# A change to a kernel

A Trainium2 kernel in raw Bass. Each change is traced through the code before it is run; then its result is given, and at the end why.

## The inputs

From the reference program:

~~~python
D_MODEL = 1024
BATCH = 1
SEQ = 512
DEPTH = 2
CTX_LEN = 256
GRID_W = 64
EPS = 1e-6
FOURIER_GROUPS = 4
FOURIER_GD = 64
FOURIER_W = FOURIER_GROUPS * FOURIER_GD
ATT_HEADS = 8
ATT_KV_HEADS = 2
ATT_GROUP = ATT_HEADS // ATT_KV_HEADS
HEAD_DIM = 64
ATT_W = ATT_HEADS * HEAD_DIM
ATT_KV_W = ATT_KV_HEADS * HEAD_DIM
HG_HEADS = 4
HG_DK = 64
HG_DV = 64
HG_W = HG_HEADS * HG_DK
MIX_W = FOURIER_W + ATT_W + HG_W
OFF_FOURIER = 0
OFF_Q = OFF_FOURIER + FOURIER_W
OFF_K = OFF_Q + ATT_W
OFF_V = OFF_K + ATT_KV_W
OFF_FF = OFF_V + ATT_KV_W
OFF_FB = OFF_FF + HG_W
OFF_I = OFF_FB + HG_W
OFF_HQ = OFF_I + HG_W
OFF_G = OFF_HQ + HG_W
PROJ_W = OFF_G + HG_W
D_FF = -(-8 * D_MODEL // (3 * 256)) * 256
ROPE_THETA = 10000.0
Q_BLOCK = 128
HG_CHUNK = 64
N_EVEN = (DEPTH + 1) // 2
N_ODD = DEPTH // 2
D_FF_2 = 2816
NORM_EPS = 1e-6
ATTN_HEADS = 8
ATTN_WIDTH = ATTN_HEADS * HEAD_DIM
ROT_DIM = HEAD_DIM // 4
ROPE_THETA_2 = 500000.0
MOBA_BLOCK = 256
MOBA_TOPK = 3
MOBA_Q_CHUNK = 32
def setup_inputs(seed=0):
    out = dict(first_inputs(seed))
    for name, value in second_inputs(seed + 1).items():
        if name != "x":
            out[name + "_2"] = value
    return out
def setup_inputs(seed=0):
    import zlib
    import numpy as np
    out = dict(_drawn_inputs(seed))
    spreads = {}
    factors = {'q_norm': 8.0,
     'k_norm': 8.0,
     'hg_norm': 4.688,
     'lru_gate_a_b_2': 39.458,
     'lru_gate_x_b_2': 8.0}
    for name, (base, spread) in spreads.items():
        noise = np.random.default_rng([zlib.crc32(name.encode()), seed]).standard_normal(out[name].shape)
        drawn = base * np.exp(spread * noise) if base else spread * noise
        out[name] = __import__('jax').numpy.asarray(drawn.astype(out[name].dtype))
    for name, factor in factors.items():
        out[name] = (out[name] * factor).astype(out[name].dtype)
    return out
~~~

## The kernel

This version passes the check below. Parts that the changes do not touch are left out, as marked.

~~~python
from contextlib import ExitStack
import numpy as np
import concourse.bass as bass
from concourse import mybir
F32 = mybir.dt.float32
F32R = mybir.dt.float32r
U8 = mybir.dt.uint8
ALU = mybir.AluOpType
ACT = mybir.ActivationFunctionType
AX_X = mybir.AxisListType.X
P = 128
D = 1024
NC = D // P
SEQ, CTX = 512, 256
TOK = SEQ + CTX
BANK = 512
DEPTH = 2
HD = 64
DFF = 2816
GROUPS = [8, 8, 6]
PANEL = NC * 2 * P
EPS = 1e-6
MOD = 6 * NC
SH_A, SC_A, G_A, SH_F, SC_F, G_F = (NC * j for j in range(6))
UF, UQ, UK, UV, UFF, UFB, UI, UHQ, UG, UN = 0, 2, 6, 7, 8, 10, 12, 14, 16, 18
# ... lines 26 to 38 left out
COL, NCOL = column_map()
class Ticket:
    def __init__(self, sem, c, k=0, i=None):
        self.sem, self.c, self.k, self.i = sem, c, k, i
    def value(self):
        return self.i * self.k + self.c if self.k else self.c
    def at(self, step):
        return Ticket(self.sem, self.c + self.k * step)
class Carry:
    def __init__(self, book):
        self.t, self.stamp = [], None
        book.carries.append(self)
        self.book = book
    def set(self, *t):
        self.t, self.stamp = list(t), self.book.loop
    def add(self, *t):
        if self.stamp is not self.book.loop:
            self.t = []
        self.t, self.stamp = self.t + list(t), self.book.loop
# ... lines 58 to 71 stand in the diff
        final = {c: list(c.t) for c in self.carries if c.stamp is loop}
        for c, t, stamp in before:
# ... lines 74 to 86 stand in the diff
            for e in self.engines:
                e.flush()
        self.loop = None
        for c in self.carries:
            if c.stamp is loop:
# ... lines 92 to 98 stand in the diff
        self.book, self.e, self.sem, self.n, self.known, self.near = book, engine, sem, 0, {}, {}
        self.pending = []
        book.engines.append(self)
    def do(self, op, *args, inc=True, sem=None, **kw):
        if not self.book.dry:
            self.flush(op.__name__ in ("activation", "copy_predicated"))
            ins = op(*args, **kw)
            if sem is not None:
                ins.then_inc(sem, 1)
            elif inc:
                ins.then_inc(self.sem, 1)
        if sem is not None or not inc:
            return None
        self.n += 1
# ... lines 113 to 119 stand in the diff
        for t in tickets:
            if t is None:
                continue
            seen = self.near.get(t.sem) if t.k else self.known.get(t.sem)
            if t.k and (seen is None or seen[0] is not self.book.loop or seen[1] < t.c) or \
                    not t.k and (seen is None or seen < t.c):
                self.pending.append(t)
                if t.k:
                    self.near[t.sem] = (self.book.loop, t.c)
                else:
                    self.known[t.sem] = t.c
    def flush(self, fence=False):
        for t in self.pending:
            self.e.wait_ge(t.sem, t.value())
        if fence and any(t.k for t in self.pending):
            self.e.nop(nofuse=True)
        self.pending = []
    def take(self, carry):
        loop = self.book.loop
        if loop is None or carry.stamp is loop:
            self.wait(*carry.t)
        elif self.book.dry:
            loop["guards"].append((self, carry))
        elif carry in loop["final"]:
            self.wait(*[Ticket(t.sem, t.c - loop["per"][t.sem], loop["per"][t.sem], loop["i"])
                        if t.sem in loop["per"] else t for t in loop["final"][carry]])
        else:
            self.wait(*carry.t)
def ds(start, n):
    return slice(start, start + n) if isinstance(start, int) else bass.ds(start, n)
MARKS = []
def program(nc, xT, cvec, cols, panels, ada_panels, w_four, lru_gates, mats, rope1, rope2, dft_x, dft_c, masks,
# ... lines 152 to 155 left out
    with stack:
        def sb(name, shape, dt=F32, scope=stack):
            return scope.enter_context(nc.sbuf_tensor(name, shape, dt))
        def semaphore(name):
            return stack.enter_context(nc.semaphore(name))
        book = Book(nc)
        T = Engine(book, nc.tensor, semaphore("tensor_done"))
        A = Engine(book, nc.scalar, semaphore("scalar_done"))
        V = Engine(book, nc.vector, semaphore("vector_done"))
        G = Engine(book, nc.gpsimd, semaphore("gpsimd_done"))
        SP = nc.sync
# ... lines 167 to 173 stand in the diff
        WL = [sb(f"WL{s}", [P, NC, 2 * P], F32R) for s in range(2)]
        C = sb("C", [P, NCOL])
# ... lines 176 to 186 stand in the diff
        def load(eng, *pairs):
            sem = semaphore(f"load_{loads[0]}")
            loads[0] += 1
            eng.flush()
            for dst, src in pairs:
                eng.e.dma_start(dst, src).then_inc(sem, 16)
            return Ticket(sem, 16 * len(pairs))
        def col(name, j=0, n=1):
            return C[:, ds(COL[name] + j, n)]
        def everyone(*engines):
            return [Ticket(e.sem, e.n) for e in (engines or (T, A, V, G))]
        for s in range(2):
            SP.dma_start(raw[:, s, :], panels[s]).then_inc(raw_in[s], 16)
        with nc.sync.Fori(1, n_panels // 2) as i:
            for s in range(2):
                SP.wait_ge(low_done, i * 2 + (s - 1))
# ... lines 203 to 208 stand in the diff
        def split(offset=0):
            n = split_n[0] + offset
            loop = book.loop
            k, i = (1, loop["i"]) if loop else (0, None)
            s = n % 2
            A.wait(Ticket(raw_in[s], 16 * (n // 2 + 1), 16 * k, i))
            A.take(used[s])
            A.do(ac.activation, WH[s].rearrange("p k n -> p (k n)"), raw[:, s, :], ACT.Copy, sem=high_done)
# ... lines 217 to 223 stand in the diff
            k2, i = (2, loop["i"]) if loop else (0, None)
            if not last:
# ... lines 226 to 231 stand in the diff
                    T.take(bank[2 + j])
                for k in range(nk):
                    T.wait(*ready(k))
                    for q, (w, x) in enumerate(((WH, XH), (WH, XL), (WL, XH))):
                        st, sp = k == 0 and q == 0, k == nk - 1 and q == 2
                        lhsT = w[s][:, k, j * P:(j + 1) * P]
                        t = T.do(te.matmul, PS[:, j, :], lhsT, x[:, k, 0:SEQ], start=st, stop=sp, inc=sp and not ctx)
                        if ctx:
                            t = T.do(te.matmul, PS[:, 2 + j, 0:CTX], lhsT, x[:, k, SEQ:TOK], start=st, stop=sp,
                                     inc=sp)
                bank[j].set(t)
                if ctx:
                    bank[2 + j].set(t)
# ... lines 245 to 251 stand in the diff
                    panel(u, nk, rhs, ready, ctx, epilogue, first + u, False)
# ... lines 253 to 260 stand in the diff
                panel(0, nk, rhs, ready, ctx, epilogue, first + 2 * pairs + u, final and u == left - 1)
# ... lines 262 to 290 stand in the diff
            return t
        def normed(XH, XL, ctx, gain, shift, free):
# ... lines 293 to 316 left out
        def split_chunks(XH, XL, src, n, ctx, src_ready, free):
            tickets = []
            N = TOK if ctx else SEQ
# ... lines 320 to 324 left out
            for c in range(n):
                t = A.do(ac.activation, XH[:, c, 0:N], src(c)[:, 0:N], ACT.Copy)
                V.wait(t)
# ... lines 328 to 371 stand in the diff
                XL = sb(f"XL_{tag}", [P, NC, N], F32R, scope)
                HH = sb(f"HH_{tag}", [P, NC, N], F32R, scope)
# ... lines 374 to 380 stand in the diff
                for g, nk in enumerate(GROUPS):
                    mark(" gu")
                    hid = Carry(book)
                    def gate_up(c, j, t, hid=hid):
# ... lines 385 to 400 left out
                        ta = A.do(ac.activation, HH[:, ds(m, 1), :], GA[0][:, :].unsqueeze(1), ACT.Copy)
                        V.wait(ta)
                        tv = V.do(ve.tensor_tensor, HL[:, ds(m, 1), :], GA[0][:, :].unsqueeze(1),
                                  HH[:, ds(m, 1), :].bitcast(F32), ALU.subtract)
                        c_GA.set(tv)
                        hid.set(tv)
# ... lines 407 to 413 stand in the diff
                    mark(" down")
                    gemm(NC // 2, nk, (HH, HL), ready_h, ctx, lambda c, j, t, g=g: down(c, g, j, t),
                         final=final and g == len(GROUPS) - 1)
# ... lines 417 to 431 stand in the diff
                for a, b, q in spans(ctx):
                    t = V.do(ve.scalar_tensor_tensor, X[:, ds(c, 1), a:b], PS[:, ds(2 * q + j, 1), 0:b - a],
# ... lines 434 to 439 stand in the diff
            A.wait(*src_t)
            A.take(c_SQ[0])
            t = A.do(ac.activation, SQ[0][:, 0:N], src, ACT.Square)
# ... lines 443 to 454 left out
        def rope(dst, src, N, tab, direct, rotate, t_src, t_dst):
# ... lines 456 to 477 left out
            V.wait(t2)
# ... lines 479 to 486 left out
        def attend(scope, tag, dest, n_chunks, prep, tiles, K, Vt, v_half, groups, t_kv, t_mask,
                   mask):
            QR = sb(f"QR_{tag}", [P, TOK], F32, scope)
            PB = [sb(f"PB{s}_{tag}", [P, TOK], F32, scope) for s in range(2)]
            PT = [sb(f"PT{s}_{tag}", [P, TOK], F32, scope) for s in range(2)]
            OT = [sb(f"OT{s}_{tag}", [P, P], F32, scope) for s in range(2)]
# ... lines 493 to 499 stand in the diff
            for grp in range(groups):
                kv_of = (lambda c: grp) if groups > 1 else (lambda c: c)
                def body(i, grp=grp):
# ... lines 503 to 537 left out
                    def turn(x, t_exp):
# ... lines 539 to 552 left out
                        half, done = low * P, []
# ... lines 554 to 558 left out
                        V.wait(t)
                        V.take(c_PT[b])
# ... lines 561 to 566 stand in the diff
                        b, nkt = x % 2, nk // P
                        done, t_inv = turned
                        T.wait(*done)
                        T.take(bank[6])
                        for kt in range(nkt):
                            t = T.do(te.matmul, PS[:, 6, 0:P], PT[b][:, kt * P:(kt + 1) * P],
                                     Vt(kv_of(c), k0 // P + kt), start=kt == 0, stop=kt == nkt - 1,
                                     inc=kt == nkt - 1)
                        c_PT[b].set(t)
                        ob = (x // 2) % 2
                        V.wait(t, t_inv)
                        if h == 0:
                            V.take(c_OT[ob])
                        v0 = v_half(grp, h) * HD
                        t = V.do(ve.tensor_scalar, OT[ob][:, h * HD:(h + 1) * HD], PS[:, 6, v0:v0 + HD], rinv[b][:],
# ... lines 582 to 605 stand in the diff
            A.wait(*t_dst)
            for j in range(n):
# ... lines 608 to 614 left out
        def fourier(l, U, ctx, t_in):
            mark("AB")
            with ExitStack() as scope:
                AB = sb(f"AB_{l}", [P, TOK // P, 2, 2, P], F32, scope)
                WF = sb(f"WF_{l}", [P, 2, 2 * P], F32, scope)
                Z = sb(f"Z_{l}", [P, 2, SEQ], F32, scope)
                FX = sb(f"FX_{l}", [P, 2, SEQ // P, SEQ], F32, scope)
                FC = sb(f"FC_{l}", [P, 2, CTX // P, CTX], F32, scope)
                G.wait(*t_in)
                t_tab = load(G, (WF[:], w_four[l]), (FX[:], dft_x), (FC[:], dft_c))
# ... lines 625 to 631 stand in the diff
                    T.take(bank[b])
                    for fc in range(2):
# ... lines 634 to 636 left out
                    A.wait(t)
                    t_ab = A.do(ac.activation, AB[:, tt].rearrange("p a b n -> p (a b n)"), PS[:, b, :], ACT.Copy)
# ... lines 639 to 645 stand in the diff
                            t = T.do(te.matmul, PS[:, fc, 0:n], AB[:, a // P + x // 2, fc, x % 2, :],
                                     tab[:, x % 2, x // 2, :], start=x == 0, stop=x == 2 * nt - 1)
# ... lines 648 to 661 left out
        def attention1(l, U, ctx, t_in):
            mark("rope_")
            with ExitStack() as scope:
# ... lines 665 to 672 left out
                T.wait(t_tab)
                V.wait(t_tab)
# ... lines 675 to 683 left out
                N = TOK if ctx else SEQ
# ... lines 685 to 698 left out
        def hgrn(l, U, ctx, t_in):
            NT = TOK // P
            mark("cum")
            with ExitStack() as scope:
# ... lines 703 to 764 left out
                N = TOK if ctx else SEQ
# ... lines 766 to 952 left out
        def mark(name):
            if dbg is not None:
                import re
                m = re.search(r"(\d+)", str(nc.get_next_instruction_name()))
                MARKS.append((int(m[1]), name))
        def checkpoint(name):
            if dbg is not None and name in dbg:
                sem = semaphore("dbg_" + name)
                t = everyone()
                G.wait(*t)
                G.flush()
                gp.dma_start(dbg[name], X[:, :, :]).then_inc(sem, 16)
                for e in (T, A, V, G):
                    e.wait(Ticket(sem, 16))
            return stop == name
        def finish(wait):
            for e in (T, V, G):
                e.flush()
            outs = semaphore("out_landed")
            A.wait(*wait)
            A.flush()
            ac.dma_start(out, X[:, :, 0:SEQ]).then_inc(outs, 16)
            ac.wait_ge(outs, 16)
        with ExitStack() as first:
            cv = sb("cv", [P, NC, 2], F32, first)
            t = load(A, (cv[:], cvec))
            A.wait(t)
            t_cv = A.do(ac.activation, cv[:], cv[:], ACT.Silu)
# ... lines 981 to 995 stand in the diff
                    U = sb(f"U_{l}", [P, UN, TOK], F32, mixing)
                    with ExitStack() as scope:
                        XH = sb(f"XHp_{l}", [P, NC, TOK], F32R, scope)
# ... lines 999 to 1005 stand in the diff
                            def epilogue(c, j, t):
                                A.wait(t)
                                ta = A.do(ac.activation, U[:, ds(c, 1), 0:SEQ], PS[:, j:j + 1, 0:SEQ], ACT.Copy)
                                bank[j].set(ta)
                                if ctx:
                                    V.wait(t)
                                    tv = V.do(ve.tensor_copy, U[:, ds(c, 1), SEQ:TOK], PS[:, 2 + j:3 + j, 0:CTX])
# ... lines 1013 to 1019 stand in the diff
                            gemm((UN - UHQ) // 2, NC, (XH, XL), ready, False, project(False), first=UHQ // 2)
                    t = fourier(l, U, full, everyone())
                    t = attention1(l, U, full, t)
                    t = hgrn(l, U, full, t)
                    with ExitStack() as scope:
                        N = TOK if full else SEQ
# ... lines 1026 to 1074 stand in the diff
            with ExitStack() as scope:
                Y = sb(f"Y_{tag}", [P, NC, SEQ], F32, scope)
                c_Y = Carry(book)
                c_Y.set(*everyone())
                def down(c, grp, j, t):
# ... lines 1080 to 1082 left out
                    if grp == 0:
                        t = V.do(ve.tensor_copy, y, PS[:, j:j + 1, :])
# ... lines 1085 to 1093 stand in the diff
                tab = sb("rope2_t", [P, 2, SEQ], F32, scope)
                cm = sb("cm", [P, P], F32, scope)
# ... lines 1096 to 1100 left out
                t_tab = load(G, (tab[:], rope2), (cm[:], causal))
                V.wait(t_tab)
# ... lines 1103 to 1115 left out
        def lru(U, t_in):
            mark("WG")
            with ExitStack() as scope:
# ... lines 1119 to 1139 left out
                for c in range(4):
# ... lines 1141 to 1175 left out
                    V.wait(t, t2)
# ... lines 1177 to 1204 left out
        for l in range(DEPTH):
# ... lines 1206 to 1210 left out
            with ExitStack() as mixing:
                U = sb(f"U2_{l}", [P, n_in, SEQ], F32, mixing)
                with ExitStack() as scope:
                    XH = sb(f"XHq_{l}", [P, NC, SEQ], F32R, scope)
# ... lines 1215 to 1221 stand in the diff
                    t = attention2(U, everyone())
                    t = lru(U, t)
                else:
                    t = short_conv(U, everyone())
                with ExitStack() as scope:
# ... lines 1227 to 1234 stand in the diff
            ffn2(f"b{l}", 3 * l + 2, final=l == DEPTH - 1)
            if checkpoint(f"b{l}2"):
# ... lines 1237 to 1239 left out
def rotation(pairs, heads=2, source=None):
    m = np.zeros((P, P), np.float32)
    for h in range(heads):
        base = (source if source is not None else h) * HD
        for first, w in pairs:
# ... lines 1245 to 1307 left out
    both = np.concatenate([gate.reshape(D, DFF // P, P), up.reshape(D, DFF // P, P)], 2).reshape(D, 2 * DFF)
    both = column_panels(both)
    out, at = [], 0
    for nk in GROUPS:
# ... lines 1312 to 1337 left out
    ada = np.concatenate([column_panels(a["w_ada"][l]) for l in range(DEPTH)], 0)
# ... lines 1339 to 1358 left out
~~~

## The check

Each version is built for the chip and then run in the instruction-level simulator with its race detector on. The run must end, and the outputs must be finite and agree with the reference within bounds. A version can fail by a data race, a semaphore race, a deadlock, NaN or inf, wrong values, a read of memory that it has not written, or a refusal by the build. The simulator fills memory that was never written with NaN and refuses most reads of bytes that still belong to an earlier tile. The race detector takes semaphore waits and drains, with what follows from them, as order. Queue order serves between TensorE's matmuls and transposes, except in the row-tile case below; on another engine it does not order a compute instruction's write after an earlier compute instruction's read, whatever the distance. It also counts as data races, when nothing orders them, two engines on one PSUM bank and 32-partition quadrant, reads included; two matmuls from different row tiles of one tiling mode into one bank and quadrant; and two Pool instructions in which different Q7 cores both read or both write the same 16 partitions, the cores being counted from each operand's start partition. A wait on an engine's compute instruction covers its earlier compute instructions. Most reads of SBUF or PSUM bytes last written under another tensor's name are refused, padding included.

## Change 1, to the kernel above

~~~diff
--- before.py
+++ after.py
@@ -58,14 +58,18 @@
 class Book:
     def __init__(self, nc):
         self.nc, self.engines, self.carries, self.loop, self.dry = nc, [], [], None, False
-    def repeat(self, steps, body):
+    def repeat(self, steps, body, peel=False):
         if steps == 1:
             body(0)
             return
+        first = 0
+        if peel:
+            body(0)
+            first = 1
         before = [(c, list(c.t), c.stamp) for c in self.carries]
         base = {e: e.n for e in self.engines}
         known = {e: dict(e.known) for e in self.engines}
-        self.loop, self.dry = {"guards": [], "final": {}, "per": {}, "i": None}, True
+        self.loop, self.dry = {"guards": [], "final": {}, "per": {}, "i": None, "first": first}, True
         loop = self.loop
         body(0)
         per = {e.sem: e.n - base[e] for e in self.engines}
@@ -74,13 +78,15 @@
             c.t, c.stamp = t, stamp
         for e in self.engines:
             e.n, e.known = base[e], known[e]
+        for c, t in final.items():
+            final[c] = [Ticket(x.sem, x.c - per[x.sem] * first) if x.sem in per else x for x in t]
         self.loop, self.dry = None, False
         for engine, carry in loop["guards"]:
             if carry in final:
                 engine.wait(*carry.t)
         for e in self.engines:
             e.flush()
-        with self.nc.Fori(0, steps) as i:
+        with self.nc.Fori(first, steps) as i:
             loop.update(per=per, final=final, i=i)
             self.loop = loop
             body(i)
@@ -92,7 +98,7 @@
                 c.t, c.stamp = [t.at(steps - 1) for t in c.t], None
         for e in self.engines:
             assert e.n == base[e] + per[e.sem]
-            e.n = base[e] + steps * per[e.sem]
+            e.n = base[e] + (steps - first) * per[e.sem]
             e.near = {}
 class Engine:
     def __init__(self, book, engine, sem):
@@ -113,7 +119,8 @@
         loop = self.book.loop
         if loop is None:
             return Ticket(self.sem, self.n)
-        return Ticket(self.sem, self.n, loop["per"].get(self.sem, 0), loop["i"])
+        per = loop["per"].get(self.sem, 0)
+        return Ticket(self.sem, self.n - per * loop["first"], per, loop["i"])
     def wait(self, *tickets):
         if self.book.dry:
             return
@@ -167,7 +174,7 @@
         te, ac, ve, gp = nc.tensor, nc.scalar, nc.vector, nc.gpsimd
         raw_in = [semaphore(f"panel_landed_{s}") for s in range(2)]
         high_done, low_done = semaphore("panel_high"), semaphore("panel_low")
-        ada_in = [semaphore(f"ada_landed_{s}") for s in range(2)]
+        ada_in = [semaphore(f"ada_landed_{s}") for s in range(8)]
         X = sb("X", [P, NC, TOK])
         raw = sb("raw", [P, 2, PANEL])
         WH = [sb(f"WH{s}", [P, NC, 2 * P], F32R) for s in range(2)]
@@ -176,11 +183,14 @@
         M = sb("M", [P, mats.shape[1], P])
         mod = sb("mod", [P, DEPTH, MOD, 2])
         SQ = [sb(f"SQ{s}", [P, TOK]) for s in range(2)]
+        SS = sb("SS", [P, TOK])
         RS = sb("RS", [P, TOK])
+        eps = sb("eps", [P, 1])
+        one = sb("one", [P, 1])
         HM = sb("HM", [P, 2])
         PS = stack.enter_context(nc.psum_tensor("PS", [P, 8, BANK], F32))
         bank = [Carry(book) for _ in range(8)]
-        c_SQ, c_RS, c_X, c_XN = [Carry(book), Carry(book)], Carry(book), Carry(book), Carry(book)
+        c_SQ, c_RS, c_SS, c_X = [Carry(book), Carry(book)], Carry(book), Carry(book), Carry(book)
         ONES, EYE, BO, RQ, D0, D1, R0, R1, R2, DC, DS = (M[:, j, :] for j in range(11))
         stack.enter_context(nc.Block())
         loads = [0]
@@ -203,6 +213,8 @@
                 SP.dma_start(raw[:, s, :], panels[bass.ds(i * 2 + s, 1)].rearrange("a p n -> p (a n)"))\
                     .then_inc(raw_in[s], 16)
         t_const = load(G, (C[:], cols), (M[:], mats), (HM[:], head_mask))
+        t_eps = V.do(ve.memset, eps[:], EPS)
+        t_one = V.do(ve.memset, one[:], 1.0)
         t_cv_x = load(A, (X[:, :, :], xT))
         split_n = [0]
         used = [Carry(book), Carry(book)]
@@ -217,7 +229,7 @@
             V.wait(Ticket(high_done, n + 1, 2 * k, i))
             V.do(ve.tensor_tensor, WL[s].rearrange("p k n -> p (k n)"), raw[:, s, :],
                  WH[s].bitcast(F32).rearrange("p k n -> p (k n)"), ALU.subtract, sem=low_done)
-        def panel(n_local, nk, rhs, ready, ctx, epilogue, p, last):
+        def panel(n_local, nk, rhs, ready, ctx, epilogue, p, last, beside=None):
             n = split_n[0] + n_local
             s = n % 2
             loop = book.loop
@@ -226,6 +238,8 @@
                 split(n_local + 1)
             XH, XL = rhs
             for j in range(2):
+                if beside:
+                    beside(j)
                 T.wait(Ticket(low_done, n + 1, k2, i))
                 T.take(bank[j])
                 if ctx:
@@ -245,7 +259,7 @@
                 if j == 1:
                     used[s].set(t)
                 epilogue(p * 2 + j, j, t)
-        def gemm(n, nk, rhs, ready, ctx, epilogue, final=False, first=0):
+        def gemm(n, nk, rhs, ready, ctx, epilogue, final=False, first=0, beside=None):
             pairs = n // 2 - (1 if final else 0)
             if pairs == 1:
                 for u in range(2):
@@ -253,8 +267,11 @@
             elif pairs > 1:
                 def body(i):
                     for u in range(2):
-                        panel(u, nk, rhs, ready, ctx, epilogue, i * 2 + (first + u), False)
-                book.repeat(pairs, body)
+                        panel(u, nk, rhs, ready, ctx, epilogue, i * 2 + (first + u), False,
+                              (lambda j: beside(i, 2 * u + j)) if beside else None)
+                    if beside:
+                        beside(i, 4)
+                book.repeat(pairs, body, pairs > 2)
             split_n[0] += 2 * pairs
             left = n - 2 * pairs
             for u in range(left):
@@ -262,29 +279,41 @@
                 split_n[0] += 1
         def spans(ctx):
             return [(0, SEQ, 0), (SEQ, TOK, 1)] if ctx else [(0, SEQ, 0)]
-        def mean_square(src, n, ctx):
+        def squares_begin(ctx):
+            V.take(c_SS)
+            c_SS.set(V.do(ve.memset, SS[:, 0:TOK if ctx else SEQ], 0.0))
+        def squares(src, u, ctx, *ready):
             N = TOK if ctx else SEQ
+            A.wait(*ready)
+            A.take(c_SQ[u])
+            t = A.do(ac.activation, SQ[u][:, 0:N].unsqueeze(1), src, ACT.Square)
+            V.wait(t)
+            V.take(c_SS)
+            t2 = V.do(ve.tensor_tensor, SS[:, 0:N], SS[:, 0:N], SQ[u][:, 0:N], ALU.add)
+            c_SQ[u].set(t2)
+            c_SS.set(t2)
+            return t
+        def squares_end(ctx):
+            T.take(c_SS)
             T.take(bank[6])
             T.take(bank[7])
+            for a, b, q in spans(ctx):
+                t = T.do(te.matmul, PS[:, 6 + q, 0:b - a], ONES, SS[:, a:b], start=True, stop=True)
+            c_SS.set(t)
+            inverse_root(6, TOK if ctx else SEQ, t)
+        def mean_square(src, n, ctx):
+            squares_begin(ctx)
+            N = TOK if ctx else SEQ
             for c in range(n):
-                u = c % 2
-                A.take(c_SQ[u])
-                A.take(c_X)
-                t = A.do(ac.activation, SQ[u][:, 0:N], src(c)[:, 0:N], ACT.Square)
-                T.wait(t)
-                for a, b, q in spans(ctx):
-                    t = T.do(te.matmul, PS[:, 6 + q, 0:b - a], ONES, SQ[u][:, a:b], start=c == 0, stop=c == n - 1)
-                c_SQ[u].set(t)
-            inverse_root(6, N, t)
+                squares(src(c)[:, 0:N].unsqueeze(1), c % 2, ctx)
+            squares_end(ctx)
         def inverse_root(b, N, t):
-            V.wait(t)
-            V.take(c_RS)
+            A.wait(t, t_eps)
+            A.take(c_RS)
             flat = PS[:, b:b + 2, :].rearrange("p b n -> p (b n)")
-            t = V.do(ve.tensor_scalar, RS[:, 0:N], flat[:, 0:N], EPS, None, ALU.add)
+            t = A.do(ac.activation, RS[:, 0:N], flat[:, 0:N], ACT.Sqrt, bias=eps[:])
             bank[b].set(t)
             bank[b + 1].set(t)
-            A.wait(t)
-            t = A.do(ac.activation, RS[:, 0:N], RS[:, 0:N], ACT.Sqrt)
             V.wait(t)
             t = V.do(ve.reciprocal, RS[:, 0:N], RS[:, 0:N])
             c_RS.set(t)
@@ -328,44 +357,80 @@
                 tickets.append(V.do(ve.tensor_tensor, XL[:, c, 0:N], src(c)[:, 0:N],
                                     XH[:, c, 0:N].bitcast(F32), ALU.subtract))
             return lambda k: [tickets[k]]
-        def modulation(l, cv, t_cv):
-            scope = ExitStack()
-            ada_raw = sb(f"ada_raw_{l}", [P, 2, NC, 2 * P], F32, scope)
-            A.wait(*everyone())
-            def body(i):
-                for s in range(2):
-                    loop = book.loop
-                    k, it = (16, loop["i"]) if loop else (0, None)
-                    A.take(c_ada[s])
-                    if not book.dry:
-                        A.flush()
-                        ac.dma_start(ada_raw[:, s, :, :].rearrange("p k n -> p (k n)"),
-                                     ada_panels[bass.ds(i * 2 + (l * MOD // 2 + s), 1)]
-                                     .rearrange("a p n -> p (a n)")).then_inc(ada_in[s], 16)
-                    T.wait(Ticket(ada_in[s], 16 * (l * MOD // 4 + 1), k, it))
-                    T.wait(t_cv)
-                    T.take(bank[4 + s])
-                    for j in range(2):
-                        for k_ in range(NC):
-                            t = T.do(te.matmul, PS[:, 4 + s, j * 2:j * 2 + 2], ada_raw[:, s, k_, j * P:(j + 1) * P],
-                                     cv[:, k_, :], start=k_ == 0, stop=k_ == NC - 1, inc=k_ == NC - 1 and j == 1)
-                    c_ada[s].set(t)
-                    V.wait(t)
-                    V.wait(t_const)
-                    bias = C[:, ds(i * 4 + (COL["b_ada"] + l * MOD + 2 * s), 2)].unsqueeze(2).broadcast_to([P, 2, 2])
-                    t = V.do(ve.tensor_tensor, mod[:, l, ds(i * 4 + 2 * s, 2), :],
-                             PS[:, 4 + s, 0:4].rearrange("p (a b) -> p a b", a=2), bias, ALU.add)
-                    bank[4 + s].set(t)
-            book.repeat(MOD // 4, body)
-            t = Ticket(V.sem, V.n)
-            V.wait(t)
-            for sc in (SC_A, SC_F):
-                t = V.do(ve.tensor_scalar, mod[:, l, sc:sc + NC, :], mod[:, l, sc:sc + NC, :], 1.0, None, ALU.add)
+        def modulation_buffers(tag, n, scope):
+            ring = sb(f"ada_{tag}", [P, n, NC, 2 * P], F32, scope)
+            AD[:] = [sb(f"AD{s}_{tag}", [P, 2, 2 * P], F32, scope) for s in range(2)]
+            for s in range(2):
+                c_ada[s].set(*everyone())
+                c_AD[s].set(*everyone())
+            return ring
+        def modulation_fetch(ring, slot, n):
+            G.take(c_ada[slot])
+            if not book.dry:
+                G.flush()
+                gp.dma_start(ring[:, slot].rearrange("p k n -> p (k n)"),
+                             ada_panels[ds(n, 1)].rearrange("a p n -> p (a n)")).then_inc(ada_in[slot], 16)
+        def modulation_terms(ring, slot, landed, both=True):
+            s = slot % 2
+            V.wait(landed, t_cv)
+            V.take(c_AD[s])
+            t = None
+            for k in range(NC):
+                V.wait(t)
+                for q in range(2 if both else 1):
+                    if k == 0:
+                        t = V.do(ve.tensor_scalar, AD[s][:, q, :], ring[:, slot, 0, :], cv[:, 0, q:q + 1], None,
+                                 ALU.mult)
+                    else:
+                        t = V.do(ve.scalar_tensor_tensor, AD[s][:, q, :], ring[:, slot, k, :], cv[:, k, q:q + 1],
+                                 AD[s][:, q, :], ALU.mult, ALU.add)
+            c_ada[slot].set(t)
+            c_AD[s].set(t)
+            return t
+        def modulation_sum(slot, l, p, terms, both=True):
+            s = slot % 2
+            b = 4 + s
+            T.wait(terms, t_one)
+            T.take(bank[b])
+            for j in range(2):
+                for q in range(2 if both else 1):
+                    t = T.do(te.matmul, PS[:, b, 2 * j + q:2 * j + q + 1], AD[s][:, q, j * P:(j + 1) * P], one[:],
+                             start=True, stop=True, inc=j == 1 and q == both)
+            c_AD[s].set(t)
+            V.wait(t, t_const)
+            n = 2 if both else 1
+            bias = C[:, ds(p * 2 + (COL["b_ada"] + l * MOD), 2)].unsqueeze(2).broadcast_to([P, 2, n])
+            t = V.do(ve.tensor_tensor, mod[:, l, ds(p * 2, 2), 0:n],
+                     PS[:, b, 0:4].rearrange("p (a b) -> p a b", a=2)[:, :, 0:n], bias, ALU.add)
+            bank[b].set(t)
+        def one_plus(l, sc, n=2):
+            t = V.do(ve.tensor_scalar, mod[:, l, sc:sc + NC, 0:n], mod[:, l, sc:sc + NC, 0:n], 1.0, None, ALU.add)
             A.wait(t)
             V.wait(t)
-            scope.close()
-        c_ada = [Carry(book), Carry(book)]
-        def ffn(tag, ctx, gain, shift, down, final=False):
+        def modulation_beside(ring, l, first, rounds, pairs, both=True):
+            n0 = ada_count[0]
+            ada_count[0] += rounds * pairs
+            plan = {1: ("F0 F1", "V0", "V1 S0", "", "S1"), 2: ("F0 F1", "V0 F2", "V1 S0 F3", "S1 V2 V3", "S2 S3")}
+            terms = {}
+            def beside(i, x):
+                loop = book.loop
+                for what in plan[rounds][x].split():
+                    m = int(what[1])
+                    p = i * (2 * rounds) + (first + m)
+                    if what[0] == "F":
+                        modulation_fetch(ring, m % 2, p + l * (MOD // 2))
+                    elif what[0] == "V":
+                        k, it = (16 * rounds, loop["i"]) if loop else (0, None)
+                        landed = 16 * (n0 + m // 2 + 1 + (0 if loop else i * rounds))
+                        terms[m] = modulation_terms(ring, m % 2, Ticket(ada_in[m % 2], landed, k, it), both)
+                    else:
+                        modulation_sum(m % 2, l, p, terms[m], both)
+            return beside
+        c_ada = [Carry(book) for _ in range(8)]
+        c_AD = [Carry(book) for _ in range(2)]
+        AD = []
+        ada_count = [0]
+        def ffn(tag, ctx, gain, shift, down, begin, final=False, ada=None):
             N = TOK if ctx else SEQ
             with ExitStack() as scope:
                 XH = sb(f"XH_{tag}", [P, NC, N], F32R, scope)
@@ -374,7 +439,8 @@
                 HL = sb(f"HL_{tag}", [P, NC, N], F32R, scope)
                 GA = [sb(f"GA{s}_{tag}", [P, N], F32, scope) for s in range(1)]
                 mark("ffn " + tag)
-                mean_square(lambda c: X[:, c, :], NC, ctx)
+                squares_end(ctx)
+                begin()
                 mark(" normed")
                 ready = normed(XH, XL, ctx, gain, shift, everyone())
                 c_GA, c_hid = Carry(book), Carry(book)
@@ -407,7 +473,7 @@
                     def c_of(c):
                         return half[0]
                     half = [0]
-                    panel_epilogue(nk, (XH, XL), ready, ctx, gate_up, half)
+                    panel_epilogue(nk, (XH, XL), ready, ctx, gate_up, half, ada(scope, g) if ada else None)
                     t_hid = hid.t
                     def ready_h(k, nk=nk, t_hid=t_hid):
                         return t_hid if k == nk - 1 else [Ticket(V.sem, t_hid[0].c - per_chunk(ctx))]
@@ -417,15 +483,18 @@
                 return everyone()
         def per_chunk(ctx):
             return 3 if ctx else 2
-        def panel_epilogue(nk, rhs, ready, ctx, gate_up, half):
+        def panel_epilogue(nk, rhs, ready, ctx, gate_up, half, beside):
             pairs = nk // 2
             def body(i):
                 for u in range(2):
                     half[0] = i * 2 + u
-                    panel(u, NC, rhs, ready, ctx, gate_up, 0, False)
-            book.repeat(pairs, body)
+                    panel(u, NC, rhs, ready, ctx, gate_up, 0, False,
+                          (lambda j: beside(i, 2 * u + j)) if beside else None)
+                if beside:
+                    beside(i, 4)
+            book.repeat(pairs, body, True)
             split_n[0] += nk
-        def add_to_x(l, g_col, ctx):
+        def add_to_x(l, g_col, ctx, sum_group, sum_ctx):
             def down(c, g, j, t):
                 V.wait(t)
                 V.take(c_X)
@@ -434,6 +503,8 @@
                              mod[:, l, ds(c + g_col, 1), q:q + 1].rearrange("p a b -> p (a b)"),
                              X[:, ds(c, 1), a:b], ALU.mult, ALU.add)
                     bank[2 * q + j].set(t)
+                if g == sum_group:
+                    t = squares(X[:, ds(c, 1), 0:TOK if sum_ctx else SEQ], j, sum_ctx, t)
                 c_X.set(t)
             return down
         def head_norm(dst, src, N, gain, src_t):
@@ -493,7 +564,7 @@
             nmax = [sb(f"nmax{s}_{tag}", [P, 1], F32, scope) for s in range(2)]
             rsum = [sb(f"rsum{s}_{tag}", [P, 1], F32, scope) for s in range(2)]
             rinv = [sb(f"rinv{s}_{tag}", [P, 1], F32, scope) for s in range(2)]
-            c_QR, c_U = Carry(book), Carry(book)
+            c_QR = Carry(book)
             c_PB, c_PT, c_OT = ([Carry(book), Carry(book)] for _ in range(3))
             c_nm, c_rs = ([Carry(book), Carry(book)] for _ in range(2))
             steps = [(q0, k0, nk, dm, h) for q0, k0, nk, dm in tiles for h in range(2)]
@@ -561,6 +632,7 @@
                         done.append(V.do(ve.tensor_copy, PT[b][:, half:nk], PS[:, 5, 0:nk - half]))
                         bank[5].set(done[-1])
                         V.wait(t_exp)
+                        V.take(c_rs[b])
                         return done, V.do(ve.reciprocal, rinv[b][:], rsum[b][:])
                     def values(x, turned):
                         q0, k0, nk, dm, h = steps[x]
@@ -582,24 +654,26 @@
                                  None, ALU.mult)
                         c_rs[b].set(t)
                         bank[6].set(t)
-                        if h == 1:
-                            T.wait(t)
-                            T.take(bank[7])
-                            t = T.do(te.transpose, PS[:, 7, 0:P], OT[ob][:, :], EYE)
-                            c_OT[ob].set(t)
-                            A.wait(t)
-                            t = A.do(ac.activation, dest(c, q0), PS[:, 7, 0:P].unsqueeze(1), ACT.Copy)
-                            bank[7].set(t)
-                            c_U.set(t)
+                        return (ob, q0, t) if h == 1 else None
+                    def turn_back(ob, q0, t):
+                        T.wait(t)
+                        T.take(bank[7])
+                        t = T.do(te.transpose, PS[:, 7, 0:P], OT[ob][:, :], EYE)
+                        c_OT[ob].set(t)
+                        A.wait(t)
+                        t = A.do(ac.activation, dest(c, q0), PS[:, 7, 0:P].unsqueeze(1), ACT.Copy)
+                        bank[7].set(t)
                     n = len(steps)
-                    exps, turns = {}, {}
+                    exps, turns, back = {}, {}, None
                     for x in range(-2, n):
                         if x + 2 < n:
                             exps[x + 2] = scores(x + 2)
                         if 0 <= x + 1 < n:
                             turns[x + 1] = turn(x + 1, exps[x + 1])
-                        if x >= 0:
-                            values(x, turns[x])
+                        if back:
+                            turn_back(*back)
+                        back = values(x, turns[x]) if x >= 0 else None
+                    turn_back(*back)
                 book.repeat(n_chunks // groups, body)
         def token_major(dst, src, n, t_src, t_dst):
             T.wait(*t_src)
@@ -625,7 +699,6 @@
                 T.wait(*t_in)
                 A.wait(*t_in)
                 V.wait(*t_in)
-                T.wait(t_tab)
                 t_ab = None
                 for tt in range((TOK if ctx else SEQ) // P):
                     b = 4 + tt % 2
@@ -639,7 +712,7 @@
                     bank[b].set(t_ab)
                 for a, n, tab in ((0, SEQ, FX), (SEQ, CTX, FC))[:2 if ctx else 1]:
                     nt = n // P
-                    T.wait(t_ab)
+                    T.wait(t_ab, t_tab)
                     for fc in range(2):
                         T.take(bank[fc])
                         for x in range(2 * nt):
@@ -981,15 +1054,34 @@
             A.wait(t_cv_x, t_const)
             V.wait(t_cv_x, t_const)
             T.wait(t_const)
-            mean_square(lambda c: X[:, c, :], NC, True)
             mark("mod0")
-            modulation(0, cv, t_cv)
+            with ExitStack() as scope:
+                ring = modulation_buffers("start", 8, scope)
+                for s in range(8):
+                    modulation_fetch(ring, s, s)
+                mean_square(lambda c: X[:, c, :], NC, True)
+                terms = {}
+                for s in range(9):
+                    if s < 8:
+                        terms[s] = modulation_terms(ring, s, Ticket(ada_in[s], 16))
+                    if s:
+                        modulation_sum(s - 1, 0, s - 1, terms[s - 1])
+                V.wait(Ticket(V.sem, V.n))
+                one_plus(0, SC_A)
+                ada_count[0] = 1
+            def ada_in_ffn(scope, g):
+                if g == 0:
+                    ada_ring.append(modulation_buffers("ffn", 2, scope))
+                    return modulation_beside(ada_ring[0], 1, 0, 1, 4)
+                return modulation_beside(ada_ring[0], 1, 8, 2, 4, False) if g == 1 else None
+            ada_ring = []
             split(0)
             for l in range(DEPTH):
                 full = l < DEPTH - 1
                 if l:
-                    mark("mod1")
-                    modulation(l, cv, t_cv)
+                    V.wait(Ticket(V.sem, V.n))
+                    one_plus(l, SC_A)
+                    one_plus(l, SC_F, 1)
                 def gain_of(j, l=l):
                     return lambda c, q: mod[:, l, j + c, q:q + 1]
                 with ExitStack() as mixing:
@@ -999,7 +1091,7 @@
                         XL = sb(f"XLp_{l}", [P, NC, TOK], F32R, scope)
                         free = everyone()
                         if l:
-                            mean_square(lambda c: X[:, c, :], NC, True)
+                            squares_end(True)
                         ready = normed(XH, XL, True, gain_of(SC_A), gain_of(SH_A), free)
                         mark("win")
                         def project(ctx):
@@ -1013,7 +1105,10 @@
                                     bank[2 + j].set(tv)
                             return epilogue
                         if full:
-                            gemm(UN // 2, NC, (XH, XL), ready, True, project(True))
+                            ring = modulation_buffers("win", 2, scope)
+                            gemm(UN // 2, NC, (XH, XL), ready, True, project(True),
+                                 beside=modulation_beside(ring, 0, 8, 2, 4))
+                            one_plus(0, SC_F)
                         else:
                             gemm(UK // 2, NC, (XH, XL), ready, False, project(False))
                             gemm((UHQ - UK) // 2, NC, (XH, XL), ready, True, project(True), first=UK // 2)
@@ -1026,49 +1121,70 @@
                         XH = sb(f"XHo_{l}", [P, NC, N], F32R, scope)
                         XL = sb(f"XLo_{l}", [P, NC, N], F32R, scope)
                         ready = split_chunks(XH, XL, lambda c: U[:, c, :], NC, full, t, t)
-                        add = add_to_x(l, G_A, full)
+                        add = add_to_x(l, G_A, full, 0, full)
+                        squares_begin(full)
                         gemm(NC // 2, NC, (XH, XL), ready, full, lambda c, j, t: add(c, 0, j, t))
                 if checkpoint(f"mix{l}"):
                     finish(everyone())
                     return
-                ffn(f"f{l}", full, gain_of(SC_F), gain_of(SH_F), add_to_x(l, G_F, full))
+                ffn(f"f{l}", full, gain_of(SC_F), gain_of(SH_F),
+                    add_to_x(l, G_F, full, len(GROUPS) - 1, full), lambda full=full: squares_begin(full),
+                    ada=ada_in_ffn if l == 0 else None)
                 if checkpoint(f"ffn{l}"):
                     finish(everyone())
                     return
-            mean_square(lambda c: X[:, c, :], NC, False)
+            squares_end(False)
+            squares_begin(False)
             V.take(c_RS)
             V.take(c_X)
             for c in range(NC):
                 t = V.do(ve.scalar_tensor_tensor, X[:, c, 0:SEQ], X[:, c, 0:SEQ], col("final", c), RS[:, 0:SEQ],
                          ALU.mult, ALU.mult)
+                t_sq = squares(X[:, c:c + 1, 0:SEQ], c % 2, False, t)
             c_RS.add(t)
-            c_X.set(t)
-        def post_norm(src, g, half, ready):
+            c_X.set(t, t_sq)
+        YS = [sb(f"YS{s}", [P, SEQ]) for s in range(2)]
+        c_YS = [Carry(book), Carry(book)]
+        for y in c_YS:
+            y.set(*everyone())
+        def post_norm(src, g, half, ready, more):
             mark("post")
             A.wait(*ready)
             V.wait(*ready)
-            mean_square(src, NC, False)
-            V.take(c_RS)
+            squares_end(False)
+            if more:
+                squares_begin(False)
             t = V.do(ve.tensor_scalar, col("post", g * NC, NC), col("post", g * NC, NC), 0.5 if half else 1.0, None,
                      ALU.mult)
             V.wait(t)
             V.take(c_X)
+            V.take(c_RS)
+            t_sq = None
+            t = scaled(0, src, g)
             for c in range(NC):
-                u = c % 2
-                V.take(c_SQ[u])
-                t = V.do(ve.scalar_tensor_tensor, SQ[u][:, 0:SEQ], src(c)[:, 0:SEQ], col("post", g * NC + c),
-                         RS[:, 0:SEQ], ALU.mult, ALU.mult)
+                t_next = scaled(c + 1, src, g) if c + 1 < NC else None
                 V.wait(t)
-                t = V.do(ve.tensor_tensor, X[:, c, 0:SEQ], X[:, c, 0:SEQ], SQ[u][:, 0:SEQ], ALU.add)
-                c_SQ[u].set(t)
-            c_RS.add(t)
-            c_X.set(t)
+                t = V.do(ve.tensor_tensor, X[:, c, 0:SEQ], X[:, c, 0:SEQ], YS[c % 2][:], ALU.add)
+                c_YS[c % 2].set(t)
+                if more:
+                    t_sq = squares(X[:, c:c + 1, 0:SEQ], c % 2, False, t)
+                t_x, t = t, t_next
+            c_RS.add(t_x)
+            c_X.set(t_x, t_sq)
+            out_ready.append(t_x)
+        def scaled(c, src, g):
+            V.take(c_YS[c % 2])
+            return V.do(ve.scalar_tensor_tensor, YS[c % 2][:], src(c)[:, 0:SEQ], col("post", g * NC + c),
+                        RS[:, 0:SEQ], ALU.mult, ALU.mult)
+        out_ready = []
         def pre_gain(g):
             return lambda c, q: col("pre", g * NC + c)
-        def store(dst, evict=True):
+        def store(dst, summed=False):
             def epilogue(c, j, t):
                 A.wait(t)
                 ta = A.do(ac.activation, dst(c), PS[:, j:j + 1, :], ACT.Copy)
+                if summed:
+                    ta = squares(PS[:, j:j + 1, :], j, False, t)
                 bank[j].set(ta)
             return epilogue
         def ffn2(tag, g, final=False):
@@ -1085,9 +1201,11 @@
                     else:
                         t = V.do(ve.tensor_tensor, y, PS[:, j:j + 1, :], y, ALU.add)
                     bank[j].set(t)
+                    if grp == len(GROUPS) - 1:
+                        squares(y, j, False, t)
                     c_Y.set(t)
-                ffn(tag, False, pre_gain(g), None, down, final)
-                post_norm(lambda c: Y[:, c, :], g, True, c_Y.t)
+                ffn(tag, False, pre_gain(g), None, down, lambda: squares_begin(False), final)
+                post_norm(lambda c: Y[:, c, :], g, True, c_Y.t, not final)
         def attention2(U, t_in):
             mark("rope2_t")
             with ExitStack() as scope:
@@ -1215,7 +1333,7 @@
                     XL = sb(f"XLq_{l}", [P, NC, SEQ], F32R, scope)
                     free = everyone()
                     mark("win")
-                    mean_square(lambda c: X[:, c, :], NC, False)
+                    squares_end(False)
                     ready = normed(XH, XL, False, pre_gain(3 * l + 1), None, free)
                     gemm(n_in // 2, NC, (XH, XL), ready, False, store(lambda c: U[:, ds(c, 1), :]))
                 if l == 0:
@@ -1227,8 +1345,9 @@
                     XH = sb(f"XHr_{l}", [P, NC, SEQ], F32R, scope)
                     XL = sb(f"XLr_{l}", [P, NC, SEQ], F32R, scope)
                     ready = split_chunks(XH, XL, lambda c: U[:, c, :], NC, False, t, t)
-                    gemm(NC // 2, NC, (XH, XL), ready, False, store(lambda c: U[:, ds(c + 8, 1), :]))
-                    post_norm(lambda c: U[:, 8 + c, :], 3 * l + 1, False, everyone())
+                    squares_begin(False)
+                    gemm(NC // 2, NC, (XH, XL), ready, False, store(lambda c: U[:, ds(c + 8, 1), :], True))
+                    post_norm(lambda c: U[:, 8 + c, :], 3 * l + 1, False, everyone(), True)
             if checkpoint(f"b{l}1"):
                 finish(everyone())
                 return
~~~

### Trace

1. The hunks in order.
 - `Book.repeat` gains `peel`, and `Fori` then starts at `first`. Ticket arithmetic, `final` and `e.n` follow.
 - `ada_in` grows from 2 to 8 semaphores.
 - `SS` [P,TOK], `eps` and `one` are new permanent SBUF tensors. `c_SS` replaces `c_XN`, and two memsets fill `eps` and `one`.
 - `panel` and `gemm` get `beside`.
 - `mean_square` becomes `squares_begin`, `squares` and `squares_end`. `inverse_root` moves its EPS add into the Sqrt bias on ScalarE.
 - `modulation` becomes buffers, fetch, terms, sum and beside: a ring of n slots plus two `AD` tiles, banks 4 and 5, DMAs from GpSimd.
 - `ffn`, `panel_epilogue` and `add_to_x` carry `begin`, `ada` and the sums.
 - `attend` delays the transpose by one step in `turn_back`. `fourier` moves its wait on `t_tab`.
 - The driver gets an 8-slot ring at the start, and 2-slot rings in the layer 0 projection and layer 0 ffn.
 - `post_norm` uses new `YS` tiles. `store`, `ffn2` and the second program's blocks use running sums.

2. Does peeling shift the waits? Take a loop of 4 trips with `per` 10 on one engine and n = 100 before it. The peeled trip leaves n = 110 = base. In the loop, the first instruction has n = 111 and ticket c = 111 - 10 with k = 10. At i = 1 this is 111, and at i = 3 it is 131. The end sets `e.n` to 110 + 3 * 10 = 140, and `t.at(steps - 1)` at 3 gives the same scale. `final` has `per * first` taken off, and `take` takes off one more `per`. At i = 1 a carried ticket thus names the peeled trip's instruction. The arithmetic agrees.

3. Do the panel waits still count? `split_n[0]` does not move during the peel, and `Ticket(low_done, n + 1, k2, i)` with i = 1 gives n + 3, the third panel. `raw_in` gives 16 * (n // 2 + 2). Both match a loop starting at 1.

4. Ring counts. The start fetches once into each of 8 slots and sets `ada_count[0] = 1`. The projection has 18 // 2 = 9 panels, so 4 pairs, with rounds 2. Its first wait on slot 0 is 16 * 2, the next 16 * 3, and each trip adds 32. The last trip (i = 3) asks for 16 * 9 on m = 2, and slot 0 has by then received 1 + 8 loads. The ffn starts from 9, adds 4, then starts from 13. Panels 8..23 finish layer 0; 0..7 and 8..23 cover layer 1. Each refetch takes `c_ada[slot]`, set by the last reader, and that reader had waited for the full count. No two loads of a slot are in flight together.

5. Does `modulation_terms` read its own accumulator too early? `V.wait(t)` precedes each k, and t is the last write of the previous k, so the dependency is closed. `AD[s]` is rewritten only after `c_AD[s]`, set by the matmul in `modulation_sum`. With `both=False`, `inc=j == 1 and q == both` is true at q = 0, and the VectorE read takes only columns 0 and 2, which were written. Banks 4 and 5 are outside the projection's 0..3.

6. Running sums: `squares` takes `c_SS` on VectorE before adding in place, and `squares_end` takes it on TensorE. `squares_begin` waits for that matmul through `c_SS`. `eps` is written by a memset that `A.wait(t, t_eps)` names. `one` is covered by `T.wait(terms, t_one)`. The writers come first under the same names.

7. Space in the layer 0 projection. The new line is `ring = modulation_buffers("win", 2, scope)`, made while `XH`, `XL` and `U` are alive. Bytes per partition:
 - X: 8 * 768 * 4 = 24576.
 - raw: 2 * 2048 * 4 = 16384.
 - WH and WL: 4 * 8192 = 32768. Running 73728.
 - SQ 6144, SS 3072, RS 3072. Running 86016.
 - mod: 2 * 48 * 2 * 4 = 768. Running 86784.
 - M: at least 11 matrices, since `range(11)` names them, 11 * 512 = 5632. Running 92416.
 - U: 18 * 768 * 4 = 55296. Running 147712.
 - XHp and XLp: 2 * 24576 = 49152. Running 196864.
 - ring: 2 * 8 * 256 * 4 = 16384. Running 213248.
 - AD: 2 * 2 * 256 * 4 = 4096. Running 217344.
 C, cv, HM, eps and one come on top.

8. Against the limit: the Trainium skill's SBUF page gives 224 KiB active less 16 KiB of DMA-descriptor scratch, about 208 KiB = 212992 bytes. The sum is over by 4352 bytes before C is counted. Could anything counted be already freed? `U` lives in `mixing`, still open. `XH` and `XL` share `scope` with the ring. The start ring was closed earlier and is not counted. `YS` comes later and is not counted. Every counted term is a printed shape of 4-byte elements. Before the change the same place held 196864 - 3072 = 193792 plus C, which fits.

9. The layer 0 ffn as a second place: 92416, plus XH, XL, HH and HL at 24576 each (98304), gives 190720. GA adds 3072, giving 193792. The ring and AD add 20480, giving 214272, over by 1280 before C. This place also does not fit, and it comes after the projection.

10. The start: 92416 + 65536 + 4096 = 162048 plus small tiles, so eight slots fit there. `YS` adds 4096 in the second program, whose `ffn2` tiles are only 512 columns wide, so that part has room.

11. Remaining places. `turn_back` for x runs one step later, before the next `values`; `OT` alternates by `(x // 2) % 2` and `V.take(c_OT[ob])` guards its reuse. `rinv[b]` is now preceded by `V.take(c_rs[b])`. In `fourier` the wait on `t_tab` now stands at the FX and FC matmuls; the WF reader's lines are partly left out. `post_norm` alternates two `YS` tiles behind `c_YS`.

12. Weighing: the ordering closes where the lines are printed. The allocation exceeds the usable space in two scopes, on every schedule and before any instruction runs, so the build should refuse first at `ring` in the projection scope. The remaining doubt is whether the builder keeps the full 16 KiB reserve. The forecast is a refusal for lack of space.

Verdict before the run: the build refuses it (chance of passing: 13 in 100).

### Result

The version passed the check.

## Why change 1 passed

A near version read memory that it had not written, or went out of bounds:

~~~text
RuntimeError: Attempt to read data for sbuf tensor mod (id: 14) accessed memory that's partially uninitialized
~~~

From that version to this one:

~~~diff
--- before.py
+++ after.py
@@ -404,6 +404,6 @@
                      PS[:, b, 0:4].rearrange("p (a b) -> p a b", a=2)[:, :, 0:n], bias, ALU.add)
             bank[b].set(t)
-        def one_plus(l, sc):
-            t = V.do(ve.tensor_scalar, mod[:, l, sc:sc + NC, :], mod[:, l, sc:sc + NC, :], 1.0, None, ALU.add)
+        def one_plus(l, sc, n=2):
+            t = V.do(ve.tensor_scalar, mod[:, l, sc:sc + NC, 0:n], mod[:, l, sc:sc + NC, 0:n], 1.0, None, ALU.add)
             A.wait(t)
             V.wait(t)
@@ -1082,5 +1082,5 @@
                     V.wait(Ticket(V.sem, V.n))
                     one_plus(l, SC_A)
-                    one_plus(l, SC_F)
+                    one_plus(l, SC_F, 1)
                 def gain_of(j, l=l):
                     return lambda c, q: mod[:, l, j + c, q:q + 1]
~~~

The delicate place is layer 1's table `mod`, now filled only in part. `ada_in_ffn` calls `modulation_beside(ada_ring[0], 1, 0, 1, 4)` with both columns for panels 0..7, then `modulation_beside(ada_ring[0], 1, 8, 2, 4, False)` for panels 8..23. `modulation_sum` writes `mod[:, l, ds(p * 2, 2), 0:n]`, with n = 1 when `both` is false. Chunks 0..15 (`SH_A`, `SC_A`) get two columns; chunks 16..47 get column 0 only. `SC_F` is chunks 32..39.

The line that keeps it right is `one_plus(l, SC_F, 1)`, which reads and rewrites `0:n`. The near version added 1.0 over both columns of `SC_F`; column 1 had no writer, hence "sbuf tensor mod (id: 14) accessed memory that's partially uninitialized". The rule is the check's: most reads of memory never written are refused, this one among them.

One column suffices in the printed consumers: layer 1 has `full` false, and `spans` then yields only q = 0 for `add_to_x`. The body of `normed` is left out. `one_plus(l, SC_A)` may read both columns because its panels ran with `both` true. The earlier `modulation` wrote both columns for every chunk, so its full-width add was safe.

On a chip. No chip run of this version is shown, and a pass in the simulator leaves that open.

The trace in hindsight. Steps 8, 9 and 12 went wrong. The sums recount correctly: 217344 bytes in the projection, 214272 in the layer 0 ffn, before `C`. The assumption was that 212992 is the builder's ceiling. The Trainium skill's SBUF page gives about 208 KiB usable after a 16 KiB scratch, yet this build accepted at least 217344, so the full 16 KiB reserve was not kept here. The counted bytes, without `C` and the small tiles, are below the page's active 224 KiB (229376). The printed code shows no reserve; step 12 named that doubt and still forecast a refusal. The second excess, in the ffn, is in the passing version as well and was accepted.

No step visited `one_plus(l, SC_F, 1)`. Step 5 followed `both=False` only as far as PSUM columns 0 and 2, and step 4 listed panels 8..23 without asking which columns of `mod` they leave unwritten. Comparing `0:n` in `modulation_sum` with `0:n` in `one_plus` shows the match before any run.

To carry over. When a change fills only some columns of a table, compare every later reader's slice, in-place updates included, with what each writer stored. A counted total between 208 and 224 KiB did not make this build refuse, so such a total is weak ground for forecasting a refusal until the size of the DMA-descriptor scratch that the kernel reserves is known.
